# A change to a kernel

A Trainium2 kernel in Tile. Each change is traced through the code before it is run; then its result is given, and at the end why.

## The inputs

From the reference program:

~~~python
D_MODEL = 2048
BATCH = 1
SEQ = 256
DEPTH = 1
MIX_WIDTH = D_MODEL
POOL_WIDTH = MIX_WIDTH // 2
POOL_WINDOWS = (2, 4, 8, 16)
POOL_GROUP = POOL_WIDTH // len(POOL_WINDOWS)
ATTN_WIDTH = MIX_WIDTH - POOL_WIDTH
HEAD_DIM = 128
N_HEADS = ATTN_WIDTH // HEAD_DIM
DILATED_PATTERNS = ((128, 1), (512, 4), (2048, 16))
MAX_WINDOW = max(w for w, _ in DILATED_PATTERNS)
Q_BLOCK = 128
IN_WIDTH = POOL_WIDTH + 3 * ATTN_WIDTH
D_FF = 4 * D_MODEL
NORM_EPS = 1e-6
N_BRANCH = 4
BRANCH_WIDTH = 512
EPS = 1e-6
N_MOD = 6
DA_HEADS = 4
DA_QK_DIM = 64
DA_V_DIM = 128
N_BUCKETS = 32
MAX_DISTANCE = 128
ML_HEADS = 4
ML_DIM = 128
ML_CONV = 4
GLA_HEADS = 4
GLA_DK = 64
GLA_DV = 128
GLA_RANK = 16
GLA_TAU = 16.0
CHUNK = 64
S5_CH = 16
S5_GROUPS = BRANCH_WIDTH // S5_CH
S5_STATE = 64
FFN_HIDDEN = -(-(8 * D_MODEL) // (3 * 256)) * 256
DA_QK_W = DA_HEADS * 2 * DA_QK_DIM
DA_V_W = DA_HEADS * DA_V_DIM
ML_W = ML_HEADS * ML_DIM
GLA_K_W = GLA_HEADS * GLA_DK
GLA_V_W = GLA_HEADS * GLA_DV
def setup_inputs(seed=0):
    out = dict(first_inputs(seed))
    for name, value in second_inputs(seed + 1).items():
        if name != "x":
            out[name + "_2"] = value
    return out
def setup_inputs(seed=0):
    import zlib
    import numpy as np
    out = dict(_drawn_inputs(seed))
    spreads = {}
    factors = {'ada_b_2': 3.315,
     'norm_g_2': 7.569,
     'gla_ba_2': 6.012,
     's5_a_re_2': 64.0,
     's5_a_im_2': 64.0,
     's5_log_dt_2': 64.0,
     's5_b_re_2': 64.0,
     's5_b_im_2': 64.0,
     's5_c_re_2': 64.0,
     's5_c_im_2': 64.0,
     's5_glu_b_2': 64.0,
     'b_gate_2': 36.443,
     'rel_bias_2': 7.784}
    for name, (base, spread) in spreads.items():
        noise = np.random.default_rng([zlib.crc32(name.encode()), seed]).standard_normal(out[name].shape)
        drawn = base * np.exp(spread * noise) if base else spread * noise
        out[name] = __import__('jax').numpy.asarray(drawn.astype(out[name].dtype))
    for name, factor in factors.items():
        out[name] = (out[name] * factor).astype(out[name].dtype)
    return out
~~~

## The kernel

This version passes the check below. Parts that the changes do not touch are left out, as marked.

~~~python
import math
from collections import deque
import numpy as np
import concourse.bass as bass
import concourse.tile as tile
from concourse import mybir
F32 = mybir.dt.float32
F32R = mybir.dt.float32r
U8 = mybir.dt.uint8
AF = mybir.ActivationFunctionType
ALU = mybir.AluOpType
AX = mybir.AxisListType
PSUM = bass.MemoryType.PSUM
# ... lines 14 to 19 stand in the diff
IN_ORDER = (("h", 0), ("u", 6), ("u", 7), ("h", 1), ("h", 2), ("u", 4), ("u", 5), ("h", 3), ("h", 4),
            ("u", 2), ("u", 3), ("h", 5), ("h", 6), ("h", 7), ("u", 0), ("u", 1))
BB = 16
LIMIT = 4.5
BIG = 1.0e30
MAGIC = 12582912.0
_COLS = {}
_n = 0
for _name, _w in (
    ("g_mix", 16), ("pool_scale", 8), ("pool_g", 8), ("attn_g", 8), ("g_mlp", 16), ("g_fin", 16),
# ... lines 30 to 41 left out
def build(tc, I, out, dbg=None, stop=None):
    nc = tc.nc
    V, S, G, E = nc.vector, nc.scalar, nc.gpsimd, nc.tensor
    dbg = dbg or {}
    queued = {"V": 0.0, "A": 0.0}
# ... lines 47 to 51 left out
    def note(e, o, ns):
        queued[e] += (70 if e == "V" else 190) * 1e-3 + free_size(o) * ns * 1e-3
    def act(o, i, f=AF.Identity, scale=1.0, bias=0.0, accum=None):
        if f == AF.Identity and isinstance(bias, float) and bias == 0.0 and isinstance(scale, float):
            f = AF.Copy
        kw = {} if accum is None else {"accum_out": accum}
        S.activation(out=o, in_=i, func=f, scale=scale, bias=bias, **kw)
        note("A", o, 0.833)
    def stt(o, a, s, b, op0, op1, accum=None, eng=None):
        kw = {} if accum is None else {"accum_out": accum}
        (eng or V).scalar_tensor_tensor(out=o, in0=a, scalar=s, in1=b, op0=op0, op1=op1, **kw)
        if eng is None:
            note("V", o, 1.04)
    def tt(o, a, b, op, eng=None):
        (eng or V).tensor_tensor(out=o, in0=a, in1=b, op=op)
        if eng is None:
            note("V", o, 1.04)
    def ts(o, a, s1, op0, s2=None, op1=None, eng=None):
        if op1 is None:
            (eng or V).tensor_scalar(out=o, in0=a, scalar1=s1, scalar2=None, op0=op0)
        else:
            (eng or V).tensor_scalar(out=o, in0=a, scalar1=s1, scalar2=s2, op0=op0, op1=op1)
        if eng is None:
            note("V", o, 0.52)
    MUL, ADD, SUB, MAX, MIN = ALU.mult, ALU.add, ALU.subtract, ALU.max, ALU.min
# ... lines 77 to 79 left out
    base = tc.alloc_tile_pool(name="base", bufs=1, side="left")
    wraw = tc.alloc_tile_pool(name="wraw", bufs=RB, side="left")
    whl = tc.alloc_tile_pool(name="whl", bufs=HB, side="left")
    apool = tc.alloc_tile_pool(name="apool", bufs=16, side="left")
    psum = tc.alloc_tile_pool(name="psum", bufs=1, space=PSUM)
    rstack = []
    def rpool(name, bufs=1):
        p = tc.alloc_tile_pool(name=name, bufs=bufs, side="right", reuse_waits="tile")
        rstack.append(p)
        return p
# ... lines 90 to 93 left out
    def pmm():
        return psum.tile([P, 512], F32, tag="mm", name="mm", bufs=4)
    def psd():
        return psum.tile([P, 512], F32, tag="sd", name="sd", bufs=3)
    def psy():
        return psum.tile([P, 512], F32, tag="sy", name="sy", bufs=1)
    cols = base.tile([P, NCOL], F32, tag="cols", name="cols")
    kc = base.tile([P, NKC], F32, tag="kc", name="kc")
    ones = base.tile([P, 1], F32, tag="ones", name="ones")
    mod = base.tile([P, 96], F32, tag="mod", name="mod")
# ... lines 104 to 108 left out
    def col(name, k=0, n=1):
        c = _COLS[name] + k
        return cols[:, c:c + n]
    def small(tag, w, bufs=2):
        return base.tile([P, w], F32, tag=tag, name=tag, bufs=bufs)
    def sq_tile():
        return base.tile([P, T], F32, tag="sqt", name="sqt", bufs=3)
    def tmp_tile():
        return base.tile([P, T], F32, tag="tmpt", name="tmpt", bufs=3)
    def row_tile(tag):
        return base.tile([P, T], F32, tag=tag, name=tag, bufs=1)
    def atile():
        return apool.tile([P, 512], F32R, tag="A", name="A")
    def split_hi(dst, src, g=None):
        act(dst[:, 0:T], src, scale=1.0 if g is None else g)
    def split_lo(dst, src, g=None):
# ... lines 125 to 128 left out
    def split(dst, src, g=None):
        split_hi(dst, src, g)
        split_lo(dst, src, g)
    class Ssq:
        def __init__(self, tag):
            self.acc = row_tile(tag)
            self.first = True
        def square(self, src, scale=1.0):
            if self.first:
                self.first = False
                act(self.acc, src, AF.Square, scale=scale)
                return lambda: None
            q = sq_tile()
            act(q, src, AF.Square, scale=scale)
            return lambda: tt(self.acc, self.acc, q, ADD)
        def add(self, src, scale=1.0):
            self.square(src, scale)()
    def token_sums(acc, name):
        ps = psd()
        for h in range(2):
            E.matmul(ps[:, h:h + 1], acc[:, h * 128:(h + 1) * 128], ones[:, 0:1], start=True, stop=True)
        return ps
    def rstd(ps, n, w=2, eps=1e-6, tag="rstd"):
        c = small(tag, w)
        ts(c, ps[:, 0:w], 1.0 / n, MUL, eps, ADD)
        act(c, c, AF.Sqrt)
        V.reciprocal(out=c, in_=c)
        return c
    def preload(f):
        act(small("pre", 1), ones, f)
    def bcast(c, dst=None):
        ps = psd()
        for h in range(2):
            E.matmul(ps[:, h * 128:(h + 1) * 128], c[:, h:h + 1].to_broadcast([P, P]), ident, start=True, stop=True)
        if dst is None:
            return ps[:, 0:T]
        act(dst, ps[:, 0:T])
    class Unit:
        def __init__(self, w, nb, mm, fin=None, start=None):
            self.w, self.nb, self.mm, self.fin, self.start = w, nb, mm, fin, start
            self.hi = self.lo = None
            self.urgent = False
    groups = []
    seq = []
    def group(units, phases=None, before=None):
        groups.append((units, phases or [list(range(units[0].nb))], before))
    state = {"dma": 0, "hi": 0, "lo": 0, "done": 0}
    raws = {}
    def issue_dma():
        while state["dma"] < len(seq) and state["dma"] < state["lo"] + RB:
            u = seq[state["dma"]]
            r = wraw.tile([P, 2048], F32, tag="raw", name="raw")
# ... lines 181 to 183 left out
    def pump_hi(most=99):
        while most and state["hi"] < state["dma"] and state["hi"] < state["done"] + HB:
# ... lines 186 to 188 left out
            u.hi = whl.tile([P, 2048], F32R, tag="hi", name="hi")
            act(u.hi[:, 0:w], raws[state["hi"]][:, 0:w])
            state["hi"] += 1
    def pump_lo():
        while state["lo"] < state["hi"]:
# ... lines 194 to 196 left out
            tt(u.lo[:, 0:w], raws.pop(state["lo"])[:, 0:w], u.hi[:, 0:w].bitcast(F32), SUB)
# ... lines 198 to 201 left out
    done = set()
    laters = []
    nexts = []
    def spawn(gen, prio=5):
        clock[1] += 1
        tasks.append([prio, clock[1], gen, 0])
        tasks.sort(key=lambda t: t[:2])
    def slot(force=False):
        clock[0] += 1
# ... lines 211 to 217 stand in the diff
            except StopIteration:
                tasks.remove(t)
    def until(name):
        while name not in done:
            slot(True)
    def drain():
        while tasks:
            slot(True)
    def settle():
        while laters:
            laters.pop(0)()
    def follow():
        now = list(nexts)
        nexts.clear()
        for f in now:
            f()
    def pe_time(us):
        for e in queued:
            queued[e] = max(0.0, queued[e] - us)
    lstack = []
    def run_group(g):
        units, phases, before = g
        if before:
            before()
        for pi, ks in enumerate(phases):
            last = pi == len(phases) - 1
            for u in units:
                if pi == 0 and u.start:
                    u.start(u)
                u.mm(u, ks)
                pe_time(5.25 * len(ks) / 16)
                if last:
                    state["done"] += 1
                    if not u.urgent:
                        pump_hi()
                    follow()
                    if u.fin:
                        u.fin(u)
                    if u.urgent:
                        settle()
                        pump_hi()
                    pump_lo()
# ... lines 260 to 271 stand in the diff
            u.count = 0
        def mm(u, ks):
            for j in ks:
                mm3(u.ps[:, 0:T], u, j, xs[j], u.count == 0, u.count == nb - 1)
                u.count += 1
# ... lines 277 to 282 stand in the diff
            if u.q == 0:
                shared["ps"] = [pmm(), pmm()]
        def mm(u, ks):
            for kk in range(4):
                j = u.q * 4 + kk
                wh = u.hi[:, kk * 512:(kk + 1) * 512]
                wl = u.lo[:, kk * 512:(kk + 1) * 512]
                for t in range(2):
                    xh = xs[j][:, t * 128:(t + 1) * 128]
                    xl = xs[j][:, T + t * 128:T + (t + 1) * 128]
                    ps = shared["ps"][t]
                    E.matmul(ps, xh, wh, start=(j == 0), stop=False)
                    E.matmul(ps, xh, wl, start=False, stop=False)
                    E.matmul(ps, xl, wh, start=False, stop=(j == 15))
        us = []
        for q in range(4):
            u = Unit(ws[q], 16, mm, (lambda u: fin(shared["ps"])) if q == 3 else None, start)
            u.q = q
            us.append(u)
        return us
    wm = I["wm"]
    wi = [0]
    def nextw():
        wi[0] += 1
        return wm[wi[0] - 1]
    env = {}
    X1 = [None] * 16
    XO = [None] * 16
    XM = [None] * 16
    def v_fin(g):
        def fin(pss):
            until("stats")
            for t in range(2):
                act(env["v1"][:, t, g * 512:(g + 1) * 512], pss[t], scale=env["r1c"][:, t:t + 1])
        return fin
    for g in range(2):
        for u in swapped([nextw() for _ in range(4)], X1, v_fin(g)):
            group([u])
    def u_fin(m):
        def fin(ps):
            if m % 2 == 0:
                env["u"] = env["mwork"].tile([P, 2, T], F32, tag="u", name="u", bufs=2)
            tt(env["u"][:, m % 2, :], ps, env["r1b"], MUL)
            if m % 2 == 1:
                spawn(pool_mix(m // 2, env["u"]), 4)
        return fin
    def pool_mix(g, u):
# ... lines 330 to 335 left out
        while step < w:
# ... lines 337 to 346 left out
        ps = psd()
# ... lines 348 to 368 left out
        def fin(ps):
            until("r1b")
            env["q"] = env["awork"].tile([P, T], F32, tag="q", name="q", bufs=2)
            stt(env["q"], ps, 128.0 ** -0.5, env["r1b"], MUL, MUL)
        return fin
    def k_fin(h):
        def fin(ps):
            k = env["awork"].tile([P, T], F32, tag="k", name="k", bufs=2)
            tt(k, ps, env["r1b"], MUL)
            spawn(dil_head(h, env["q"], k), 3)
# ... lines 379 to 381 left out
        ps = psd()
# ... lines 383 to 397 left out
        V.reciprocal(out=dn, in_=dn)
# ... lines 399 to 430 left out
    def wo_unit(m):
        def start(u):
            ps = pmm()
            ps2 = psy() if m == 0 else pmm() if m == 1 else ps
            u.ps = [ps[:, 0:T], ps2[:, T:2 * T]]
            u.n = [0, 0]
        def mm(u, ks):
            for j in ks:
                until(f"pool{j // 2}" if j < 8 else f"head{j - 8}")
                i = j // 8
                mm3(u.ps[i], u, j, XO[j], u.n[i] == 0, u.n[i] == 7)
                u.n[i] += 1
# ... lines 443 to 461 left out
        u.urgent = m >= 14
# ... lines 463 to 468 left out
    us = [wo_unit(m) for m in range(16)]
# ... lines 470 to 472 left out
    FF = [None] * 16
    def up_fin(c, j):
        def fin(ps):
            until("mlp_r")
            z = tmp_tile()
            tt(z, ps, env["r1b"], MUL)
            stt(z, z, 0.0, z, MAX, MUL)
            FF[j] = env["bp"].tile([P, 512], F32R, tag="B", name="B", bufs=BB)
            split_hi(FF[j], z)
            laters.append(lambda: split_lo(FF[j], z))
        return fin
    def down_fin(c, m):
        def fin(ps):
            x = env["x"][:, m, :]
            tt(x, x, ps, ADD)
            if c == 3:
                laters.append(env["ssq_f"].square(x))
                laters.append(env["ssq_g"].square(x, col("g_fin", m)))
        return fin
    LATE = [list(range(14)), [14, 15]]
    for c in range(4):
        us = [dense(nextw(), XM, up_fin(c, j), urgent=j >= 14) for j in range(16)]
        if c == 0:
            group(us[0:2], LATE)
            us = us[2:]
        for u in us:
            group([u])
        us = [dense(nextw(), FF, down_fin(c, m), urgent=c == 3 and m == 15) for m in range(16)]
        group(us[0:2], LATE)
        for u in us[2:]:
            group([u])
    n_block1 = len(groups)
    H = [None] * 16
# ... lines 506 to 508 left out
    def copy_fin(key, tag, scale=1.0, after=None):
        def fin(ps):
            proj[key] = pj(tag)
            act(proj[key], ps, scale=scale)
            if after:
                after()
        return fin
    def silu2_fin(key, tag):
        def fin(ps):
            t = tmp_tile()
            act(t, ps, AF.Tanh, scale=0.5)
            proj[key] = pj(tag)
            stt(proj[key], t, 1.0, ps, ADD, MUL)
        return fin
    def tanh_fin(key, tag, after=None):
        def fin(ps):
            proj[key] = pj(tag)
            act(proj[key], ps, AF.Tanh, scale=0.5)
            if after:
                after()
        return fin
    def conv_fin(key, tag, tile_i, s):
        def fin(ps):
            y = tmp_tile()
            act(y, ps, scale=col("conv", 24 + tile_i))
            proj[key] = pj(tag)
            def taps():
                for j in (2, 1, 0):
                    d = 3 - j
                    stt(y[:, d:T], ps[:, 0:T - d], col("conv", j * 8 + tile_i), y[:, d:T], MUL, ADD)
                nexts.append(silu)
            def silu():
                t = tmp_tile()
                act(t, y, AF.Tanh, scale=0.5)
                ts(y, y, 0.5 * s, MUL)
                stt(proj[key], t, 1.0, y, ADD, MUL)
            laters.append(taps)
        return fin
    def vtok_fin(key, tag, ext=0):
        def fin(pss):
            w = 128 + ext
            v = env["pj"].tile([P, 2, 4, w], F32, tag=tag, name=tag, bufs=1)
            for t in range(2):
                act(v[:, t, :, 0:128], pss[t].rearrange("p (h d) -> p h d", d=128))
            if ext:
                V.memset(v[:, :, :, 128:w], 1.0)
# ... lines 555 to 575 stand in the diff
        group([dense(nextw(), H, silu2_fin(("gr", j), f"pc{4 + j}"))], None, start_d if j == 0 else None)
    for j in range(4):
        group([dense(nextw(), H, conv_fin(("mq", j), f"pb{j}", j, 1.0))])
    for j in range(4):
        group([dense(nextw(), H, conv_fin(("mk", j), f"pb{4 + j}", 4 + j, 128.0 ** -0.5))])
    for u in swapped([nextw() for _ in range(4)], H, vtok_fin("mv", "pvb", 2)):
        group([u])
    for j in range(4):
        group([dense(nextw(), H, tanh_fin(("mo", j), f"pb{8 + j}"))])
    def start_b():
        done.add("b_in")
    def before_a():
        until("c_out")
    for j in range(4):
        group([dense(nextw(), H, copy_fin(("dq", j), f"pc{j}", 0.125))], None, before_a if j == 0 else None)
    for j in range(4):
        group([dense(nextw(), H, copy_fin(("dk", j), f"pc{4 + j}"))], None, start_b if j == 0 else None)
    for u in swapped([nextw() for _ in range(4)], H, vtok_fin("dv", "pv")):
        group([u])
    def start_a():
        done.add("a_in")
    def chain(*fs):
        for f in fs:
            yield from f()
    outs = {}
    ready = {}
    class Work:
        def __init__(self, name):
            self.pool = rpool(name)
        def __call__(self, tag, shape, bufs=1, dt=F32):
            return self.pool.tile(shape, dt, tag=tag, name=tag, bufs=bufs)
        def end(self):
            rfree(self.pool)
    def otile():
        return env["op"].tile([P, 2048], F32R, tag="O", name="O", bufs=1)
    def logsig(x, e):
        act(e, x, AF.Abs)
        act(e, e, AF.Exp, scale=-1.0)
        act(e, e, AF.Ln, bias=1.0)
        stt(x, x, 0.0, e, MIN, SUB)
    def head_scale(ss, gain):
        ts(ss, ss, 1.0 / 128.0, MUL, 1e-6, ADD)
        yield
        act(ss, ss, AF.Sqrt)
        V.reciprocal(out=ss, in_=ss)
        ts(ss, ss, gain, MUL)
    def back(key):
        y, mulkey = ready[key]
        o4 = otile()
        res = [o4[:, 512 * h:512 * h + 512] for h in range(4)]
        for h0 in range(0, 6, 2):
            for h in (h0 - 2, h0 - 1) if h0 else ():
                o = res[h]
                if key == "d":
                    act(o[:, 0:T], y[h], scale=0.25)
# ... lines 631 to 646 left out
    def gla():
# ... lines 648 to 657 left out
        ps = psd()
# ... lines 659 to 664 left out
        ks = [wk("gk", [P, 2, T], 2) for _ in range(2)]
        for i in range(2):
            for m in range(2):
                G.tensor_copy(out=qs[i][:, m], in_=proj[("gq", m)])
                G.tensor_copy(out=ks[i][:, m], in_=proj[("gk", m)])
# ... lines 670 to 760 left out
    def mlstm():
# ... lines 762 to 764 left out
        sm = proj["sm"]
# ... lines 766 to 777 left out
        act(rh, rh, AF.Exp, scale=-1.0)
        yield 2
        ps = psd()
# ... lines 781 to 829 left out
    def diffattn():
# ... lines 831 to 865 left out
        def head(h, bias):
# ... lines 867 to 869 left out
            for m in range(2):
                o = 64 * m
                ps = psd()
# ... lines 873 to 875 left out
                mx = small("mx", 2, 4)
                V.tensor_tensor_reduce(s[:, 0:128], ps[:, 0:128], bias[:, 0:128], 1.0, -3.0e38, ADD, MAX, mx[:, 0:1])
                V.tensor_tensor_reduce(s[:, 128:384], ps[:, 128:384], bias[:, 128:384], 1.0, -3.0e38, ADD, MAX, mx[:, 1:2])
                note("V", s, 1.6)
                ts(mx, mx, -1.0, MUL)
# ... lines 881 to 887 left out
            V.reciprocal(out=dn, in_=dn)
            ts(dn[:, 2:4], dn[:, 2:4], nl, MUL)
            for c0, c1, t in ((0, 128, 0), (128, 384, 1)):
                ts(pr[1][:, c0:c1], pr[1][:, c0:c1], dn[:, 2 + t:3 + t], MUL)
                stt(pr[0][:, c0:c1], pr[0][:, c0:c1], dn[:, t:t + 1], pr[1][:, c0:c1], MUL, ADD)
            yield 2
            pt = psd()
# ... lines 895 to 899 left out
            op = psd()
# ... lines 901 to 903 left out
            for t in range(2):
                sq = sq_tile()
                act(sq[:, 0:128], op[:, t * 128:(t + 1) * 128], AF.Square, accum=ss[:, t * 4 + h:t * 4 + h + 1])
            act(dv[:, :, h, :], op[:, 0:T].rearrange("p (t d) -> p t d", d=128))
            done.add(f"da{h}")
        for h in range(4):
            if h >= 2:
                while f"da{h - 2}" not in done:
                    yield
            bias = nxt
            spawn(head(h, bias), 5)
# ... lines 915 to 918 left out
        while not all(f"da{h}" in done for h in range(4)):
            yield
        yield from head_scale(ss, 0.8)
        dd = dv.rearrange("p t h d -> p (t h) d")
        tt(dd, dd, ss.unsqueeze(2).to_broadcast([P, 8, 128]), MUL)
        wk.end()
# ... lines 925 to 930 stand in the diff
        act(w["dt"], ldt, AF.Exp)
        tt(w["t1"], w["dt"], are, MUL)
        act(w["mag"], w["t1"], AF.Exp)
        tt(w["th"], w["dt"], aim, MUL)
        ts(w["k"], w["th"], 1.0 / (2 * math.pi), MUL, MAGIC, ADD)
        ts(w["k"], w["k"], -MAGIC, ADD)
# ... lines 937 to 939 left out
        for c in (c1, c2, c3):
            stt(w["th"], w["k"], -c, w["th"], MUL, ADD)
        ts(w["th"], w["th"], 3.1415925, MIN, -3.1415925, MAX)
        ts(w["rho"], w["th"], 1.0 / (2 * math.pi), MUL)
        ts(w["rhi"], w["rho"], MAGIC / 4096.0, ADD)
        ts(w["rhi"], w["rhi"], -MAGIC / 4096.0, ADD)
        for i, c in enumerate((c1, c2, c3)):
            stt(w["t1"], w["rhi"], -c, w["th"] if i == 0 else w["t1"], MUL, ADD)
        ts(w["rlo"], w["t1"], 1.0 / (2 * math.pi), MUL)
        yield
        act(w["t1"], w["th"], AF.Sin)
        act(w["t2"], w["th"], AF.Sin, scale=0.5)
        tt(w["abi"], w["t1"], w["mag"], MUL)
        tt(w["t2"], w["t2"], w["t2"], MUL)
        ts(w["t2"], w["t2"], -2.0, MUL, 1.0, ADD)
        tt(w["abr"], w["t2"], w["mag"], MUL)
        ts(w["abr"], w["abr"], -1.0, ADD)
# ... lines 957 to 959 left out
        V.reciprocal(out=w["rd"], in_=w["t1"])
# ... lines 961 to 966 left out
        tt(w["t1"], w["t1"], w["t2"], SUB)
# ... lines 968 to 970 left out
        for i in range(2):
            G.memset(bbd[i], 0.0)
        z2 = []
        def table(s):
            f = wk("s_f", [P, T])
            kk = wk("s_k", [P, T])
            act(kk, iota, scale=w["rho"][:, s:s + 1], bias=MAGIC)
            yield
            tab = tabs[s] = wk("s_tab", [P, 2, T], 2)
            ts(kk, kk, -MAGIC, ADD)
            stt(f, iota, w["rhi"][:, s:s + 1], kk, MUL, SUB)
            stt(f, iota, w["rlo"][:, s:s + 1], f, MUL, ADD)
            ts(f, f, 0.5, MIN, -0.5, MAX)
# ... lines 984 to 991 left out
        for ut in range(4):
            us = slice(4 * ut, 4 * ut + 4)
# ... lines 994 to 1018 left out
            for r in range(4):
# ... lines 1020 to 1036 left out
                for i in range(2):
                    V.tensor_tensor_scan(t1[:, i], mg, t3[:, i], 0.0, MUL, ADD)
                    note("V", t1[:, i], 2.1)
# ... lines 1040 to 1044 left out
                tt(t1[:, 0], t2[:, 0], t2[:, 1], SUB)
# ... lines 1046 to 1053 left out
            stt(y, u, col("s5_d", ut), yp[:, 0:T], MUL, ADD)
            yield
            g = wk("s_k", [P, T])
            act(g, y, AF.Square)
            ts(g, g, 0.044715, MUL, 1.0, ADD)
            tt(g, g, y, MUL)
            yield
            act(g, g, AF.Tanh, scale=math.sqrt(2.0 / math.pi))
            stt(u, g, 1.0, y, ADD, MUL)
# ... lines 1063 to 1065 left out
        ts(hb, col("glu_b", 0, 4), 0.5, MUL)
        gates = []
        for m in range(4):
# ... lines 1069 to 1071 left out
            ps = psd()
# ... lines 1073 to 1077 left out
            act(t, ps[:, 0:T], AF.Tanh, scale=0.25, bias=hb[:, m:m + 1])
            gates.append(t)
        yield
        for m in range(4):
            stt(z2[m], gates[m], 1.0, z2[m], ADD, MUL)
        done.add("d_ready")
        ready["d"] = (z2, None)
    B2 = [None] * 16
    gt = {}
    def gate_fin(i, m):
        def fin(ps):
            t = env["tp"].tile([P, T], F32, tag="gt", name="gt", bufs=4)
            act(t, ps, AF.Tanh, scale=0.5, bias=hbg[:, i * 16 + m:i * 16 + m + 1])
# ... lines 1091 to 1097 stand in the diff
            pass
        def mm(u, ks):
            xs = outs[key]
            for mi in range(4):
                m = m0 + mi
                ps = pmm()
                for k in range(4):
                    mm3(ps[:, 0:T], u, mi * 4 + k, xs[k], k == 0, k == 3)
                mg = env["mg"][:, m, :]
                if pi == 0:
                    stt(mg, gt[m], 1.0, ps[:, 0:T], ADD, MUL)
                else:
                    t = tmp_tile()
                    stt(t, gt[m], 1.0, ps[:, 0:T], ADD, MUL)
                    tt(mg, mg, t, ADD)
                if pi == 3:
                    nexts.append(lambda m=m, mg=mg: b2_split(m, mg))
        return Unit(nextw(), 16, mm, None, start)
    def before_pass(pi, key):
        def f():
            if pi == 0:
                start_a()
            else:
                until(key + "_ready")
                spawn(back(key), 1)
        return f
    def before_branch(pi, key):
        def f():
            until(key + "_out")
            if pi == 0:
                mgp = tc.alloc_tile_pool(name="mgp", bufs=1, side="left", reuse_waits="tile")
                lstack.append(mgp)
                env["mg"] = mgp.tile([P, 16, T], F32, tag="mg", name="mg")
            if pi == 3:
                env["end_branches"]()
        return f
    ORDER = (("c", 2), ("b", 1), ("a", 0), ("d", 3))
    for pi, (key, bi) in enumerate(ORDER):
        for mq in range(4):
            for mi in range(4):
                m = mq * 4 + mi
                group([dense(nextw(), H, gate_fin(bi, m))], None, before_pass(pi, key) if m == 0 else None)
            group([branch_unit(pi, key, mq * 4)], None, before_branch(pi, key) if mq == 0 else None)
    def mix_fin(m):
        def fin(ps):
            f = env["ssq_x"].square(ps)
            act(env["mg"][:, m, :], ps, scale=env["s1"][:, m:m + 1])
            laters.append(f)
        return fin
    n_mix = len(groups)
    us = [dense(nextw(), B2, mix_fin(m), urgent=m == 15) for m in range(16)]
    def before_mix():
        env["start_mix"]()
    group(us[0:2], LATE, before_mix)
    for u in us[2:]:
# ... lines 1153 to 1169 stand in the diff
    def ffo_fin(c, m):
        def fin(ps):
            f = env["mg"][:, m, :]
            if c == 0:
                act(f, ps)
            else:
                tt(f, f, ps, ADD)
            if c == 2:
                g = env["ssq_x"].square(f)
                act(f, f, scale=env["c3"][:, m:m + 1])
                laters.append(g)
        return fin
    def before_ffn():
        env["start_ffn"]()
    wf = I["wf"]
# ... lines 1185 to 1197 stand in the diff
        for u in us[2:]:
            group([u])
    assert wi[0] == wm.shape[0], (wi[0], wm.shape)
    for units, phases, before in groups:
        for u in units:
            seq.append(u)
    def ada(tile, bufs, n0, n1, name, gaps=(1,)):
        ts_ = []
        at = [n0]
        lag = bufs - 1
        def take():
            t = ts_.pop(0)
            stt(t, t, 1.0, env["cs"], MUL, MUL, accum=mod[:, at[0]:at[0] + 1])
            at[0] += 1
        while "cs" not in done:
            yield
        for n in range(n0, n1 + max(lag, 1)):
# ... lines 1215 to 1217 left out
            if n < n1:
                ts_.append(tile())
                nc.sync.dma_start(out=ts_[-1], in_=I["ada"][n])
# ... lines 1221 to 1223 left out
        done.add(name)
    def make_cs(pool):
        env["cs"] = pool.tile([P, 2048], F32, tag="cs", name="cs")
        nc.sync.dma_start(out=env["cs"], in_=I["c"].to_broadcast([P, 2048]))
        def silu():
            yield 4
            act(env["cs"], env["cs"], AF.Silu)
            done.add("cs")
        done.discard("cs")
        spawn(silu())
    env["dram"] = tc.alloc_tile_pool(name="dram", bufs=1, space=DRAM)
    with tc.manual_schedule():
        xin = I["x"]
        nc.sync.dma_start(out=cols, in_=I["cols"])
        xp = tc.alloc_tile_pool(name="xp", bufs=1, side="left", reuse_waits="tile")
        lstack.extend([base, wraw, whl, apool, xp])
        x0 = env["x"] = xp.tile([P, 16, T], F32, tag="x", name="x")
        bp = rpool("bp")
        env["bp"] = bp
        x0p = rpool("x0p")
# ... lines 1244 to 1248 left out
        V.memset(ones, 1.0)
        ts(hbg, col("b_gate", 0, 64), 0.5, MUL)
        env["psg"] = small("psg", 8, 1)
# ... lines 1252 to 1267 left out
        env["r1b"] = row_tile("r1b")
        def first_stats():
# ... lines 1270 to 1282 left out
            done.add("stats")
            yield
            bcast(env["r1c"], env["r1b"])
            done.add("r1b")
        spawn(first_stats(), 0)
        env["ssq_p"] = Ssq("ssqp")
        env["ssq_a"] = Ssq("ssqa")
        for j in range(16):
            XO[j] = bp.tile([P, 512], F32R, tag="B", name="B", bufs=BB)
        cur = [0]
        def run_until(n):
            while cur[0] < n:
                run_group(groups[cur[0]])
                cur[0] += 1
        def finish():
            while rstack:
                rfree(rstack[-1])
            for p in reversed(lstack):
                p.release()
            psum.release()
            env["dram"].release()
        run_until(32)
# ... lines 1305 to 1311 left out
        env["ssq_m"] = Ssq("ssqm")
        run_until(46)
        rfree(env["mwork"])
        rfree(env["awork"])
        adap = rpool("adap")
        make_cs(adap)
        spawn(ada(lambda: adap.tile([P, 2048], F32, tag="ada", name="ada", bufs=3), 3, 0, 80, "ada", (2, 1)), 9)
        env["ssq_f"] = Ssq("ssqp")
        env["ssq_g"] = Ssq("ssqa")
        run_until(n_block1 - 6)
        until("ada")
        rfree(adap)
        ab = mod[:, 0:80]
        tt(ab, ab, col("ada_b", 0, 80), ADD)
        s0 = small("s0", 16, 1)
        ts(s0, mod[:, 16:32], 1.0, ADD)
        tt(s0, s0, col("g_fin", 0, 16), MUL)
        tt(s0, s0, col("ng", 0, 16), MUL)
        s1 = small("s1", 16, 1)
        tt(s1, mod[:, 32:48], col("ng", 16, 16), MUL)
        env["s1"] = s1
# ... lines 1333 to 1381 stand in the diff
            rfree(pjp)
            cs2 = rpool("cs2")
            make_cs(cs2)
            b2 = env["bp2"] = tc.alloc_tile_pool(name="bp2", bufs=1, side="left", reuse_waits="tile")
            lstack.append(b2)
        def start_mix():
            follow()
            xp2 = rpool("xp2")
            env["x"] = xp2.tile([P, 16, T], F32, tag="x2", name="x2")
            for i in range(4):
# ... lines 1392 to 1415 stand in the diff
        env["end_branches"], env["start_mix"], env["start_ffn"] = end_branches, start_mix, start_ffn
        if stop == "branch":
            run_until(n_mix)
            drain()
# ... lines 1420 to 1426 stand in the diff
        run_until(len(groups) - 1)
        preload(AF.Sqrt)
        run_until(len(groups))
        drain()
        rb = bcast(rstd(token_sums(env["ssq_x"].acc, "x"), 2048.0))
        x, mg = env["x"], env["mg"]
        for k in range(16):
            tt(mg[:, k], mg[:, k], rb, MUL)
# ... lines 1435 to 1446 left out
def _constants():
# ... lines 1448 to 1470 left out
    j, tt = p[:, None], p[None, :]
    for lv, half in enumerate((64, 32, 16, 8, 4, 2, 1)):
# ... lines 1473 to 1589 left out
~~~

## The check

Each version is built for the chip and then run in the instruction-level simulator with its race detector on. The run must end, and the outputs must be finite and agree with the reference within bounds. A version can fail by a data race, a semaphore race, a deadlock, NaN or inf, wrong values, a read of memory that it has not written, or a refusal by the build. The simulator fills memory that was never written with NaN and refuses most reads of bytes that still belong to an earlier tile. Tile gives a tile its slot at its first write; tiles of one tag take their slots in the order in which the code first writes them, while other ready work may be reordered; a deadlock over slots is found when the kernel is built.

## Change 1, to the kernel above

~~~diff
--- before.py
+++ after.py
@@ -14,6 +14,7 @@
 DRAM = bass.MemoryType.DRAM
 P = 128
 T = 256
+ZT = 258
 KT = 16
 RB = 3
 HB = 3
@@ -211,7 +212,7 @@
         for t in list(tasks):
             if t[3] > clock[0]:
                 continue
-            if not force and (queued["V"] > LIMIT or queued["A"] > LIMIT):
+            if not force and t[0] and (queued["V"] > LIMIT or queued["A"] > LIMIT):
                 break
             try:
                 t[3] = clock[0] + (next(t[2]) or 1)
@@ -260,12 +261,12 @@
                     settle()
                 if len(ks) >= 8 or last and len(phases) > 3:
                     slot()
-    def mm3(ps, u, j, x, start, stop):
+    def mm3(ps, u, j, x, start, stop, n=T):
         wh = u.hi[:, j * 128:(j + 1) * 128]
         wl = u.lo[:, j * 128:(j + 1) * 128]
-        E.matmul(ps, wh, x[:, 0:T], start=start, stop=False)
-        E.matmul(ps, wh, x[:, T:2 * T], start=False, stop=False)
-        E.matmul(ps, wl, x[:, 0:T], start=False, stop=stop)
+        E.matmul(ps, wh, x[:, 0:n], start=start, stop=False)
+        E.matmul(ps, wh, x[:, n:2 * n], start=False, stop=False)
+        E.matmul(ps, wl, x[:, 0:n], start=False, stop=stop)
     def dense(w, xs, fin, nb=KT, urgent=False):
         def start(u):
             u.ps = pmm()
@@ -277,6 +278,40 @@
         u = Unit(w, nb, mm, lambda u: fin(u.ps[:, 0:T]), start)
         u.urgent = urgent
         return u
+    ahead = {"row": None, "fins": []}
+    def dense_ahead(w, zs, fin):
+        def start(u):
+            while len(ahead["fins"]) == 4:
+                slot(True)
+            u.ps = pmm()
+        def mm(u, ks):
+            for j in ks:
+                mm3(u.ps[:, 0:ZT], u, j, zs[j], j == 0, j == 15, ZT)
+        def end(u):
+            def normed():
+                c = small("zc", 1, 3)
+                ts(c, u.ps[:, T:T + 1], 1.0, MUL)
+                z = tmp_tile()
+                tt(z, u.ps[:, 0:T], ahead["row"], MUL)
+                ts(z, z, c, ADD)
+                fin(z)
+            if ahead["row"] is None:
+                ahead["fins"].append(normed)
+            else:
+                normed()
+        return Unit(w, KT, mm, end, start)
+    def norm_known(row):
+        ahead["row"] = row
+        for f in ahead["fins"]:
+            f()
+        ahead["fins"].clear()
+    def shift_columns(z, shift):
+        b = shift.to_broadcast([P, 2])
+        G.tensor_copy(out=z[:, T:ZT], in_=b)
+        tt(z[:, ZT + T:2 * ZT], b, z[:, T:ZT].bitcast(F32), SUB, G)
+    def scaled_split(z, src, g):
+        act(z[:, 0:T], src, scale=g)
+        stt(z[:, ZT:ZT + T], src, g, z[:, 0:T].bitcast(F32), MUL, SUB)
     def swapped(ws, xs, fin):
         shared = {}
         def start(u):
@@ -555,21 +590,18 @@
             proj[key] = v
         return fin
     OUTER = [[k] for k in range(16)]
-    units2 = [dense(nextw(), H, copy_fin("sm", "sm"))]
-    for j in range(2):
-        units2.append(dense(nextw(), H, copy_fin(("gk", j), f"pc{j}")))
-    for j in range(2):
-        units2.append(dense(nextw(), H, copy_fin(("gq", j), f"pc{2 + j}", 0.125)))
-    group(units2[0:2], OUTER)
-    for u in units2[2:]:
-        group([u])
-    def start_c():
-        env["s5work"] = Work("s5")
-        spawn(chain(gla, mlstm, diffattn), 5)
+    Z1 = [None] * 16
+    N_AHEAD = 6
+    units2 = [("sm", "sm", 1.0), (("gk", 0), "pc0", 1.0), (("gk", 1), "pc1", 1.0),
+              (("gq", 0), "pc2", 0.125), (("gq", 1), "pc3", 0.125)]
+    units2 += [(("s5u", j), f"s5u{j}", 1.0) for j in range(4)]
+    for i, (key, tag, scale) in enumerate(units2):
+        if i < N_AHEAD:
+            group([dense_ahead(nextw(), Z1, copy_fin(key, tag, scale))])
+        else:
+            group([dense(nextw(), H, copy_fin(key, tag, scale))], None, (lambda: env["end_ahead"]()) if i == N_AHEAD else None)
     def start_d():
         spawn(s5(), 6)
-    for j in range(4):
-        group([dense(nextw(), H, copy_fin(("s5u", j), f"s5u{j}"))], None, start_c if j == 0 else None)
     for u in swapped([nextw() for _ in range(4)], H, vtok_fin("gv", "pv")):
         group([u])
     for j in range(4):
@@ -925,6 +957,8 @@
         done.add("a_ready")
         ready["a"] = (dv, None)
     def s5():
+        while "spilled" not in done:
+            yield
         wk = env["s5work"]
         are, aim, ldt = col("a_re", 0, 16), col("a_im", 0, 16), col("log_dt", 0, 16)
         w = {n: wk("s_" + n, [P, 16]) for n in ("dt", "mag", "th", "k", "t1", "t2", "rho", "rhi", "rlo", "abr", "abi", "fr", "fi", "rd")}
@@ -1091,7 +1125,7 @@
             gt[m] = t
         return fin
     def b2_split(m, mg):
-        B2[m] = env["bp2"].tile([P, 512], F32R, tag="B2", name="B2", bufs=BB)
+        B2[m] = env["bp2"].tile([P, 2 * ZT], F32R, tag="B2", name="B2", bufs=BB)
         split(B2[m], mg, 0.5)
     def branch_unit(pi, key, m0):
         def start(u):
@@ -1153,17 +1187,23 @@
         group([u], None, (lambda: env["before_last_mix"]()) if u is us[15] else None)
     H2 = [None] * 16
     F2 = [None] * 16
+    Z2 = [None] * 16
     def ffa_fin(j):
         def fin(ps):
             t = env["tp"].tile([P, T], F32, tag="gt", name="gt", bufs=4)
             act(t, ps, AF.Silu)
             gt["a"] = t
         return fin
-    def ffg_fin(j):
+    def ffg_fin(c, j):
         def fin(ps):
             z = tmp_tile()
             tt(z, gt["a"], ps, MUL)
-            F2[j] = env["bp2"].tile([P, 512], F32R, tag="B2", name="B2", bufs=BB)
+            if c == 0 and j < 4:
+                if j == 0:
+                    env["f2"] = otile()
+                F2[j] = env["f2"][:, 512 * j:512 * j + 512]
+            else:
+                F2[j] = env["bp2"].tile([P, 2 * ZT], F32R, tag="B2", name="B2", bufs=BB)
             split_hi(F2[j], z)
             laters.append(lambda: split_lo(F2[j], z))
         return fin
@@ -1185,13 +1225,19 @@
     for c, n in enumerate((16, 16, 12)):
         us = []
         for j in range(n):
-            us.append(dense(nextw(), H2, ffa_fin(j)))
-            us.append(dense(nextw(), H2, ffg_fin(j), urgent=j >= n - 2))
+            for fin in (ffa_fin(j), ffg_fin(c, j)):
+                if c == 0 and len(us) < N_AHEAD:
+                    us.append(dense_ahead(nextw(), Z2, fin))
+                else:
+                    us.append(dense(nextw(), H2, fin, urgent=j >= n - 2 and len(us) % 2 == 1))
         if c == 0:
             group(us[0:2], OUTER, before_ffn)
-            us = us[2:]
+            for u in us[2:N_AHEAD]:
+                group([u])
+            group([us[N_AHEAD]], None, lambda: env["end_ahead2"]())
+            us = us[N_AHEAD + 1:]
         for u in us:
-            group([u])
+            group([u], None, (lambda: env["start_ada2"]()) if c == 1 and u is us[0] else None)
         us = [dense(nextw() if n == 16 else wf[m], F2, ffo_fin(c, m), nb=n, urgent=c == 2 and m == 15) for m in range(16)]
         late = [list(range(n - 2)), [n - 2, n - 1]]
         group(us[0:2], late)
@@ -1333,49 +1379,79 @@
         s2 = small("s2", 16, 1)
         ts(s2, mod[:, 64:80], 1.0, ADD)
         tt(s2, s2, col("ng", 32, 16), MUL)
-        run_until(n_block1 - 1)
-        preload(AF.Sqrt)
-        run_until(n_block1)
+        x = env["x"]
+        zp = tc.alloc_tile_pool(name="zp", bufs=1, side="left", reuse_waits="tile")
+        lstack.append(zp)
+        z1 = zp.tile([P, 16, 2 * ZT], F32R, tag="z", name="z")
+        nz = 0
+        for i in range(6):
+            run_until(n_block1 - 5 + i)
+            for k in range(nz, min(nz + 3, 11 + i)):
+                Z1[k] = z1[:, k]
+                shift_columns(Z1[k], mod[:, k:k + 1])
+                scaled_split(Z1[k], x[:, k], s0[:, k:k + 1])
+                nz += 1
+            if i == 4:
+                preload(AF.Sqrt)
+        assert nz == 16
         if stop == "mlp":
             dump("dx", env["x"])
             dump("dmod", mod[:, 0:80])
             return finish()
-        ps = psd()
-        for i, n in enumerate(("ssq_f", "ssq_g")):
-            for h in range(2):
-                E.matmul(ps[:, 2 * i + h:2 * i + h + 1], env[n].acc[:, h * 128:(h + 1) * 128], ones[:, 0:1], start=True, stop=True)
-        rc = small("rc", 4)
-        ts(rc, ps[:, 0:4], 1.0 / 2048.0, MUL)
-        ts(rc[:, 0:2], rc[:, 0:2], 1e-6, ADD)
-        stt(rc[:, 2:4], rc[:, 0:2], 1e-6, rc[:, 2:4], MUL, ADD)
-        act(rc, rc, AF.Sqrt)
-        V.reciprocal(out=rc, in_=rc)
-        rr = bcast(rc[:, 2:4])
-        x = env["x"]
         def modulate(dst, k, src, s, shift, rb):
             z = tmp_tile()
             stt(z, src, s[:, k:k + 1], rb, MUL, MUL)
             act(dst[:, 0:T], z, bias=mod[:, shift + k:shift + k + 1])
             stt(dst[:, T:], z, mod[:, shift + k:shift + k + 1], dst[:, 0:T].bitcast(F32), ADD, SUB)
-        for k in range(16):
-            H[k] = atile()
-            modulate(H[k], k, x[:, k], s0, 0, rr)
         rfree(bp)
         env["tp"] = rpool("tp")
-        op = env["op"] = rpool("op")
         pjp = env["pj"] = rpool("pjp")
         x2d = env["dram"].tile([P, 16, T], F32, tag="x2d", name="x2d")
-        def spill():
+        def into_block2():
+            ps = psd()
+            for i, n in enumerate(("ssq_f", "ssq_g")):
+                for h in range(2):
+                    E.matmul(ps[:, 2 * i + h:2 * i + h + 1], env[n].acc[:, h * 128:(h + 1) * 128], ones[:, 0:1], start=True, stop=True)
+            rc = small("rc", 4)
+            ts(rc, ps[:, 0:4], 1.0 / 2048.0, MUL)
+            ts(rc[:, 0:2], rc[:, 0:2], 1e-6, ADD)
+            stt(rc[:, 2:4], rc[:, 0:2], 1e-6, rc[:, 2:4], MUL, ADD)
+            yield
+            act(rc, rc, AF.Sqrt)
+            V.reciprocal(out=rc, in_=rc)
+            yield
+            row = row_tile("ssqa")
+            bcast(rc[:, 2:4], row)
             bcast(rc[:, 0:2], env["r1b"])
-            yield
+            norm_known(row)
+            for k in range(16):
+                H[k] = atile()
+                modulate(H[k], k, x[:, k], s0, 0, row)
+                if k in (5, 10):
+                    yield
+            done.add("H")
+            for k in range(16):
+                tt(x[:, k], x[:, k], env["r1b"], MUL, G)
+                ts(x[:, k], x[:, k], col("g_fin", k), MUL, eng=G)
+            while "ahead" not in done:
+                yield
+            yield
+            lstack.pop().release()
             for i in range(4):
-                for k in range(4 * i, 4 * i + 4):
-                    stt(x[:, k], x[:, k], col("g_fin", k), env["r1b"], MUL, MUL)
                 nc.sync.dma_start(out=x2d[:, 4 * i:4 * i + 4], in_=x[:, 4 * i:4 * i + 4])
-                yield
+            yield 2
             lstack.pop().release()
+            op = env["op"] = tc.alloc_tile_pool(name="op", bufs=1, side="left", reuse_waits="tile")
+            lstack.append(op)
+            env["s5work"] = Work("s5")
             done.add("spilled")
-        spawn(spill(), 0)
+        def end_ahead():
+            until("H")
+            done.add("ahead")
+            ahead["row"] = None
+        env["end_ahead"] = end_ahead
+        spawn(into_block2(), 0)
+        spawn(chain(gla, mlstm, diffattn), 5)
         def end_branches():
             drain()
             env["s5work"].end()
@@ -1392,24 +1468,38 @@
                 nc.sync.dma_start(out=env["x"][:, 4 * i:4 * i + 4], in_=x2d[:, 4 * i:4 * i + 4])
             env["ssq_x"] = Ssq("ssqm")
         def start_ffn():
-            spawn(ada(lambda: otile().bitcast(F32), 1, 80, 96, "ada3", (4,)), 9)
             rb = bcast(rstd(token_sums(env["ssq_x"].acc, "x"), 2048.0))
             x, mg = env["x"], env["mg"]
-            sq = Ssq("ssqp")
-            pend = []
+            acc = row_tile("ssqp")
             for k in range(16):
+                Z2[k] = env["bp2"].tile([P, 2 * ZT], F32R, tag="B2", name="B2", bufs=BB)
+                shift_columns(Z2[k], mod[:, 48 + k:49 + k])
                 tt(mg[:, k], mg[:, k], rb, MUL)
                 tt(x[:, k], x[:, k], mg[:, k], ADD)
-                pend.append(sq.square(x[:, k]))
-                if k >= 2:
-                    pend.pop(0)()
-            for f in pend:
-                f()
-            rb = bcast(rstd(token_sums(sq.acc, "x"), 2048.0))
-            for k in range(16):
-                H2[k] = atile()
-                modulate(H2[k], k, x[:, k], s2, 48, rb)
+                scaled_split(Z2[k], x[:, k], s2[:, k:k + 1])
+                q = acc if k == 0 else sq_tile()
+                act(q, x[:, k], AF.Square)
+                if k:
+                    tt(acc, acc, q, ADD, G)
             env["ssq_x"] = Ssq("ssqm")
+            def into_ffn():
+                c = rstd(token_sums(acc, "x"), 2048.0)
+                yield
+                row = row_tile("ssqa")
+                bcast(c, row)
+                norm_known(row)
+                for k in range(16):
+                    H2[k] = atile()
+                    modulate(H2[k], k, x[:, k], s2, 48, row)
+                    if k in (5, 10):
+                        yield
+                done.add("H2")
+            spawn(into_ffn(), 0)
+        def end_ahead2():
+            until("H2")
+        def start_ada2():
+            spawn(ada(lambda: otile().bitcast(F32), 1, 80, 96, "ada2", (3,)), 9)
+        env["end_ahead2"], env["start_ada2"] = end_ahead2, start_ada2
         def before_last_mix():
             preload(AF.Sqrt)
         env["before_last_mix"] = before_last_mix
@@ -1420,7 +1510,7 @@
             dump("mg", env["mg"])
             return finish()
         run_until(len(groups) - 24)
-        until("ada3")
+        until("ada2")
         tt(mod[:, 80:96], mod[:, 80:96], col("ada_b", 80, 16), ADD)
         c3 = env["c3"] = small("c3", 16, 1)
         tt(c3, mod[:, 80:96], col("ng", 48, 16), MUL)
~~~

### Trace

1. Hunks in order.
- `ZT = 258` is a new width.
- `slot` lets priority-0 tasks ignore `LIMIT`.
- `mm3` takes `n`.
- `dense_ahead`, `norm_known`, `shift_columns` and `scaled_split` are new. They hold "mm" PSUM tiles across units and use tags "zc" and "tmpt".
- `units2` becomes nine units, six of them reading `Z1`. `start_c` goes.
- `s5` waits for "spilled".
- "B2" tiles widen from 512 to 516 columns.
- `ffg_fin` puts four F2 slices into one "O" tile.
- The FFN list gets six ahead units, and "ada2" starts at c=1.
- Pool `zp` (16×516 F32R) is new on the left.
- `into_block2` replaces the straight code and `spill`. `op` moves to the left side and `s5work` is made later.
- `start_ffn` builds `Z2`, and `into_ffn` builds `H2`.

2. Shapes in `mm3`. With n=258 the moving operands are `x[:, 0:258]` and `x[:, 258:516]`, and the output is `u.ps[:, 0:ZT]`, 1032 bytes of a 2 KiB bank. The Trainium skill limits one matmul output to one bank of 512 fp32, so this fits. Start and stop are j==0 and j==15 over 16 trips of three matmuls: one group per bank.

3. Is every column of Z written before it is read? `z[:, 0:T]` and `z[:, ZT:ZT + T]` come from `scaled_split`. `z[:, T:ZT]` (256, 257) and `z[:, ZT + T:2 * ZT]` (514, 515) come from `shift_columns`. That covers 0 to 515. The GPSIMD operands are all SBUF, and the outputs are F32R tiles.

4. Algebra. Columns 0–255 hold W·(x·s); column 256 holds W·shift. `normed` gives ps·row + c, which equals W·(x·s·rb + shift), as `modulate` followed by W would. `tt(z, u.ps[:, 0:T], ahead["row"], MUL)` has one PSUM input, as VectorE requires.

5. Is x[:, k] final when `Z1[k]` is made? The last five groups are m = 11..15, so after `run_until(n_block1 - 5 + i)` tiles 0..10+i are done, and the bound is 11+i. nz runs 3, 6, 9, 12, 15, 16. At i=4 the limit is 15 and at i=5 it is 16. `tt(x, x, ps, ADD)` is issued in the fin itself, and the assert agrees. s0 was computed earlier.

6. Held PSUM. The "mm" tag has bufs=4. If `norm_known` has not run by then, units 0..3 have put `normed` into `fins`, and unit 4 calls `slot(True)` until `fins` is empty before `pmm()`. `norm_known` is reached by a priority-0 task that uses only `psd()`, and it issues the readers of the held tiles before unit 4's first matmul. Could `normed` re-append itself? No: the append is in `end`, not in `normed`. In the FFN the opening pair has two starts and no fins yet; its last phase runs `slot()`, so `into_ffn` begins in time.

7. `row_tile("ssqa")` has one slot. The old occupant is `ssq_g.acc`, whose last readers are the matmuls emitted at the top of `into_block2`. Unit m=15 is urgent, so `settle()` has run the pending squares. In `into_ffn` the old row was last read by `modulate` in block 2. `acc` in "ssqp" likewise replaces `ssq_f`, read long before.

8. Spill and pools. `lstack` ends in xp, zp. `into_block2` waits for "ahead", set by `end_ahead` before group 6, when all six Z1 units have been emitted; it pops zp, issues the x2d DMAs, pops xp, then allocates `op`. Left order stays LIFO: op, then mgp, then bp2. GPSIMD rewrites x only after all 16 `modulate` calls in program order, and Tile orders accesses to the tile.

9. `spawn(chain(gla, mlstm, diffattn), 5)` now happens before any projection. Does gla wait? Its first lines (648–657) are left out. If it waits for "spilled", gq and gk are ready, since ahead units 1..4 precede "ahead", and `s5work` lies under its own pool. Undecided by printed lines. `s5` has an explicit guard.

10. "B2" now has width 516, and `split_lo`'s slice is in left-out lines 125–128. A slice open to the end would mismatch 256 against 260; undecided. `mm3` with n=T reads 0:256 and 256:512, consistent with `split_hi`.

11. B2 slots in the FFN. Z2 takes all 16 after the mix units have read B2. F2[4] is first written by unit 9, after the six Z2 readers. F2[0..3] sit in an `otile`, whose previous readers are the pass-3 branch units. "ada2" starts before c=1, after all c=0 down units have read `f2`, so `otile`'s single slot frees.

12. "tmpt" has three slots. `norm_known` in the FFN issues a0: #1; g0: #2 and #3, with #3 kept for the `laters` entry `split_lo(F2[j], z)`; a1: #4; g1: #5 and #6, with #6 kept. Does #6 block on #3? If slots rotated strictly, #6 would need #3's slot, whose last reader is emitted later: a deadlock. Tile allocates from a free pool, though. #4 is finished by earlier instructions, so a slot is free. Afterwards #3 and #6 hold two, and the third serves each `modulate` and unit 4's z in turn, until `laters` is settled.

13. Weight order. sm, gk, gq, s5u keep the former `nextw()` order, and FFN a/g pairs alternate as before. `len(us) % 2 == 1` marks the g unit. FFN group count is unchanged (pair plus singles), so `len(groups) - 24` lands in the same place, and `until("ada2")` matches the new name.

14. Space. zp adds 33,024 bytes beside apool, wraw, whl and xp, with bp and later tp and pjp on the right. NCOL, NKC and the pj tags are not printed in full, so the total cannot be formed. Moving op and s5work after zp's release offsets part of it.

15. Forecast. No printed line leads to a failure. The riskiest new access is the "tmpt" reuse in step 12, closed by free-pool allocation; if that failed it would be a build deadlock. After it come the unseen gla guard, the `split_lo` slice and the space total. A pass is the likelier result.

Verdict before the run: it passes the check (chance of passing: 69 in 100).

### Result

The version passed the check.

## Why change 1 passed

A near version deadlocked:

~~~text
DeadlockException: Deadlock detected!
Tile mm_21294 (needed by I-21295, InstMatmult from kernel.py::267) is waiting for a slot of tag 'mm' (without tag= or offset=, a tile's tag is its name) of pool 'psum' (bufs=4); all of that tag's slots are held by mm_21074, mm_21078, mm_21184, mm_21239.
Tile hi_21343 (needed by I-21344, InstActivation from kernel.py::59) is waiting for a slot of tag 'hi' (without tag= or offset=, a tile's tag is its name) of pool 'whl' (bufs=3); all of that tag's slots are held by hi_21178, hi_21233, hi_21288.
[cut]
~~~

From that version to this one:

~~~diff
--- before.py
+++ after.py
@@ -213,5 +213,5 @@
             if t[3] > clock[0]:
                 continue
-            if not force and (queued["V"] > LIMIT or queued["A"] > LIMIT):
+            if not force and t[0] and (queued["V"] > LIMIT or queued["A"] > LIMIT):
                 break
             try:
@@ -282,4 +282,6 @@
     def dense_ahead(w, zs, fin):
         def start(u):
+            while len(ahead["fins"]) == 4:
+                slot(True)
             u.ps = pmm()
         def mm(u, ks):
~~~

The place most likely to break is PSUM tag "mm", four slots. While `ahead["row"]` is None, each `dense_ahead` unit leaves its bank's only readers in `ahead["fins"]`, to be written later by `norm_known`. If a fifth unit writes its matmul first, it waits for a slot whose release comes after it.

The near version shows this: `mm_21294` waits while four "mm" tiles hold the tag. Ids `mm_21074` and `mm_21078` lie close together, which likely marks the FFN pair, whose two `start` calls run together; block 2's ahead units are grouped singly. There `start_ffn` has just queued sixteen rounds of Scalar and Vector work, so likely `queued` stayed above `LIMIT` and `slot` broke before running `into_ffn`. The "hi" wait is likely a consequence.

Two places differ, one changed condition and one added two-line loop. `if not force and t[0] and (...)` lets priority-0 tasks run despite the backlog; by count, the slots after the pair's two units then reach `norm_known` with two fins. `while len(ahead["fins"]) == 4: slot(True)` forces it before a fifth `pmm()` in any case. Neither change was run alone. The deciding rule, readers written before a further tile of a full tag where `tc.manual_schedule()` fixes each engine's order and those readers need work written behind that tile's first write on the same engine (here the `bcast` matmul that makes `row`, on TensorE), comes from the code and the message.

On a chip. No chip run of this version is shown, and a pass in the simulator leaves that open.

The trace in hindsight. The forecast was right, and step 6 looked at the deciding place: it found that four tiles can be held and the `while` that guards against a fifth, though without the `LIMIT` gate. Step 15 ranked "tmpt" reuse as riskiest; the near version broke on "mm".

Step 12 is false in "`norm_known` in the FFN issues a0 … a1 … g1". `slot()` follows each unit of the opening pair, and `into_ffn` yields once before `norm_known`, so only a0 and g0 are pending; a1 and g1 run `normed` at their own ends. One product, not two, is then held as `modulate` starts.

Step 7 is false in "the old row was last read by `modulate` in block 2". By the count of slots, `modulate` ends in the slot after gq1, and the `normed` of s5u0 reads that row later, at its own end. The conclusion stands, since that read also comes before `into_ffn`.

Steps 9, 10 and 14 rested on left-out lines (gla's start, `split_lo`, the space total). The pass settles those doubts for the check. Step 12's free-pool closure was an assumption.

To carry over. When a change defers the readers of PSUM tiles to a task, count the tiles that can be held before that task is sure to run, and check that a backlog limit cannot skip it before the tag's next tile.
